# A change to a kernel

A Trainium2 kernel in raw Bass. Each change is traced through the code before it is run; then its result is given, and at the end why.

## The inputs

From the reference program:

~~~python
D_MODEL = 1024
BATCH = 1
SEQ = 256
DEPTH = 1
DEC_BATCH = 8
DEC_SEQ = 1
PAST_LEN = 2048
PAGE_SIZE = 128
D_MIX = D_MODEL
CONV_CH = D_MIX // 2
CONV_WIDTH = 31
GDN_HEADS = 4
GDN_DK = 128
GDN_DV = 128
GDN_QK = GDN_HEADS * GDN_DK
GDN_V = GDN_HEADS * GDN_DV
QKV_CH = 2 * GDN_QK + GDN_V
SHORT_CONV = 4
GDN_CHUNK = 64
N_MEM = 256
X_HEADS = 4
X_HEAD_DIM = D_MODEL // X_HEADS
N_EXPERTS = 32
TOP_K = 4
D_EXPERT = D_MODEL
SWIGLU_LIMIT = 7.0
SWIGLU_ALPHA = 1.702
NORM_EPS = 1e-6
OFF_QKV = 2 * CONV_CH
OFF_Z = OFF_QKV + QKV_CH
OFF_A = OFF_Z + GDN_V
OFF_B = OFF_A + GDN_HEADS
P_IN = OFF_B + GDN_HEADS
kernel_name = 'hymba_conformer_gdn_moe_step'
~~~

The reference program's inputs, by name, type and shape:

~~~text
x_prompt: float32 [1, 256, 1024]
mem_prompt: float32 [1, 256, 1024]
x_sample: float32 [8, 1, 1024]
state_conformer_conv: float32 [1, 8, 30, 512]
state_gdn_conv: float32 [1, 8, 3, 1536]
state_gdn: float32 [1, 8, 4, 128, 128]
cache_mem_k: float32 [1, 8, 256, 4, 256]
cache_mem_v: float32 [1, 8, 256, 4, 256]
w_in: float32 [1, 1024, 3080]
b_glu: float32 [1, 1024]
w_dw: float32 [1, 31, 512]
b_dw: float32 [1, 512]
ln_g: float32 [1, 512]
ln_b: float32 [1, 512]
w_sc: float32 [1, 4, 1536]
a_log: float32 [1, 4]
dt_bias: float32 [1, 4]
g_onorm: float32 [1, 128]
w_out: float32 [1, 1024, 1024]
g_mix: float32 [1, 1024]
g_xattn: float32 [1, 1024]
g_mem: float32 [1, 1024]
w_xq: float32 [1, 1024, 1024]
w_mk: float32 [1, 1024, 1024]
w_mv: float32 [1, 1024, 1024]
w_xo: float32 [1, 1024, 1024]
g_moe: float32 [1, 1024]
w_router: float32 [1, 1024, 32]
b_router: float32 [1, 32]
w_gu: float32 [1, 32, 1024, 2048]
b_gu: float32 [1, 32, 2048]
w_dn: float32 [1, 32, 1024, 1024]
b_dn: float32 [1, 32, 1024]
g_final: float32 [1024]
~~~

## The kernel

This version passes the check below. Parts that the changes do not touch are left out, as marked.

~~~python
import math
from contextlib import ExitStack
import concourse.bass as bass
from concourse import mybir
ALU = mybir.AluOpType
ACT = mybir.ActivationFunctionType
AX = mybir.AxisListType
F32 = mybir.dt.float32
I32 = mybir.dt.int32
U32 = mybir.dt.uint32
P = 128
def pre_moe_jobs(levels, sample_groups):
    jobs = [("x_t", c) for c in range(6)] + [("gmix",), ("x_t", 6), ("x_t", 7), ("x_root",)]
    jobs += [("qkv", 0), ("param", 0), ("param", 1), ("short_hist",), ("ab",), ("qkv", 1), ("ab_t",)]
    jobs += [("qkv", 2), ("qkv", 3)] + [("conv_hist", j) for j in range(2)]
    for f in range(4, 9):
        jobs += [("qkv", f)]
        if f == 5:
            jobs += [("decay_small",)]
        if f == 6:
            jobs += [("tail_g", 0)]
        if f == 7:
            jobs += [("row_t",)]
    jobs += [("qkv", 9), ("qkv", 10), ("tail_g", 1), ("qkv", 11)]
    jobs += [("z", 0)] + [("l2", f) for f in (4, 5, 6, 7)] + [("tail_g", 2)]
    jobs += [("decay_row", 0), ("decay_row", 1), ("beta_row", 0), ("beta_row", 1)]
    jobs += [("l2", f) for f in (0, 1, 2, 3)] + [("z", 1), ("kk", 0), ("kk", 1), ("z", 2)]
    jobs += [("inv_t", 0, 0), ("inv_t", 0, 1)]
# ... lines 29 to 31 left out
    for lv in range(1, levels):
        jobs += turned[lv] + [("inv_x", lv, 0), ("inv_x", lv, 1)]
        jobs += solved[lv] + [("inv_d", lv, 0), ("inv_d", lv, 1)]
        if lv < levels - 1:
            jobs += merged[lv] + [("inv_t", lv, 0), ("inv_t", lv, 1)]
    jobs += [("s_rd",), ("w_neg",), ("v_new", 0), ("mem_t", 0), ("mem_t", 1), ("state", 0), ("o_t", 0), ("s_vrow",)]
    jobs += [("mem_t", 2), ("mem_t", 3), ("v_new", 1), ("mem_t", 4), ("mem_t", 5), ("state", 1), ("o_t", 1)]
    jobs += [("mem_t", 6), ("mem_t", 7), ("mk", 0)]
    jobs += [("s_outer", g) for g in range(sample_groups)]
    jobs += [("mk", 1), ("mk", 2)] + [("o_norm", h) for h in range(4)] + [("mk", 3), ("ln_mean",), ("mv", 0)]
    jobs += [("mk_t", j) for j in range(4)] + [("ln_var",), ("mv", 1)]
    jobs += [("w_out", d) for d in range(8)]
    jobs += [("q_s",), ("x_norm",)] + [("xq", d) for d in range(8)]
    for t in range(2):
        jobs += [("score", t, 0), ("score", t, 1)]
# ... lines 47 to 56 stand in the diff
    (x_prompt, mem_prompt, x_sample, st_conf, st_short, st_gdn, cache_k, cache_v, w_in, b_glu, w_dw, b_dw,
     ln_g, ln_b, w_sc, a_log, dt_bias, g_onorm, w_out, g_mix, g_xattn, g_mem, w_xq, w_mk, w_mv, w_xo, g_moe,
     w_router, b_router, w_gu, b_gu, w_dn, b_dn, g_final) = a
    (y_prompt, y_sample, o_conf_p, o_short_p, o_gdn_p, o_mem_k, o_mem_v, o_conf_s, o_short_s, o_gdn_s) = outs
    TP = x_prompt.shape[1]
    TS = x_sample.shape[0]
    T = TP + TS
    D = x_prompt.shape[2]
    KT = D // P
    NT = TP // P
    H = st_gdn.shape[2]
    BH = TS * H
    E = w_gu.shape[1]
# ... lines 70 to 73 left out
    QF = w_sc.shape[2] // P
# ... lines 75 to 77 left out
    XD = cache_k.shape[4]
# ... lines 79 to 86 left out
    ROWS = [(0, 0, P), (1, P, P), (2, TP, TS)]
    with ExitStack() as ctx:
# ... lines 89 to 92 left out
        def sem(name):
            if name not in sems:
                sems[name] = ctx.enter_context(nc.semaphore(name))
            return sems[name]
        banks = ctx.enter_context(nc.psum_tensor("banks", [P, 8 * 512], F32))
        bank = [banks[:, 512 * i:512 * (i + 1)] for i in range(8)]
# ... lines 99 to 102 left out
        def ps(key):
            return bank[job(key) % 8]
        def open_bank(pe, key):
            n = job(key)
            if n >= 8:
                pe.wait_ge(sem(f"drained{n % 8}"), n // 8)
# ... lines 109 to 111 left out
        def filled(ins, key):
            ins.then_inc(sem(f"filled{job(key) % 8}"), 1)
        def drained(ins, key):
            ins.then_inc(sem(f"drained{job(key) % 8}"), 1)
        first_banks = [job(("h_tok", i)) % 8 for i in (4, 5, 0, 1)]
        def wait_filled(eng, *key):
            eng.wait_ge(sem(f"filled{job(key) % 8}"), uses(key))
        def wait_drained(eng, *key):
            eng.wait_ge(sem(f"drained{job(key) % 8}"), uses(key))
        ring = sb("ring", [P, 12, 2048])
        region_m = sb("region_m", [P, 8192])
        region_p = sb("region_p", [P, 10560])
# ... lines 124 to 127 left out
        ident = sb("ident", [P, P])
        tri = sb("tri", [P, P])
        tri_strict = sb("tri_strict", [P, P])
        ones = sb("ones", [P, P])
# ... lines 132 to 134 left out
        xT = sb("xT", [P, KT, T])
        hT = sb("hT", [P, KT, T])
        mix = sb("mix", [P, KT, T])
# ... lines 138 to 141 left out
        wab = sb("wab", [P, KT, E])
        iota_s = wab.rearrange("p k n -> p (k n)")[:, 0:2 * SLOTS]
        own_slot = wab.rearrange("p k n -> p (k n)")[:, 2 * SLOTS:2 * SLOTS + E]
        wr = carve(late, 1576, KT * E, "p (k n) -> p k n", k=KT)
# ... lines 146 to 152 left out
        qkv = carve(region_p, 3204, QF * T, "p (f t) -> p f t", f=QF)
# ... lines 154 to 189 left out
        qT = carve(region_p, 0, KT * T, "p (c t) -> p c t", c=KT)
        oT = carve(region_p, 2112, KT * T, "p (c t) -> p c t", c=KT)
# ... lines 192 to 215 left out
        x3_sq = carve(region_p, 0, KT * T)
        x3_sq_long = carve(region_p, 0, KT * T + 32 - TS)
# ... lines 218 to 225 left out
        h_tok = carve(region_p, 0, 3 * D, "p (t d) -> p t d", t=3)
# ... lines 227 to 231 left out
        mask = carve(region_p, 3392, 3 * E, "p (t e) -> p t e", t=3)
# ... lines 233 to 241 left out
        hg_rows = carve(region_p, 4904, 512)
# ... lines 243 to 355 left out
        def _(sp):
# ... lines 357 to 387 left out
            for g, (_, w, c0) in enumerate(GROUPS):
# ... lines 389 to 412 left out
                if g:
                    sp.dma_start(wslot(g), cols(w, c0)).then_inc(sem(f"group{g % 4}"), 16)
# ... lines 415 to 434 left out
            for n in (4, 5, 6, 7):
                if n == 4:
                    wait_filled(sp, "s_attn", 1)
                elif n == 6:
                    for d in range(8):
                        wait_filled(sp, "attn", d)
# ... lines 441 to 443 left out
            wait_filled(sp, "s_attn_t")
# ... lines 445 to 448 left out
            wait_drained(sp, "logits_t")
            fetch(9)
            for i in range(6):
                wait_filled(sp, "h_tok", i)
# ... lines 453 to 487 left out
        def _(pool):
            pool.memset(ones[:, :], 1.0).then_inc(sem("ones_set"), 1)
# ... lines 490 to 553 left out
            for j in range(3):
                wait_drained(pool, "tail_g", j)
                c0 = j * 512
                pool.dma_start(o_short_p[0, 0, :, c0:c0 + 512], tail_g_rows[j][0:HS, :]).then_inc(sem("tails_out"), 16)
                pool.dma_start(o_short_s[0, :, HS - 1, c0:c0 + 512], tail_g_rows[j][HS:HS + TS, :]).then_inc(
# ... lines 559 to 582 left out
            for d in range(8):
                wait_drained(pool, "attn", d)
            wait_filled(pool, "s_attn", 1)
# ... lines 586 to 590 left out
        def _(pe):
            def project(key, g, f, src, width, ready=None):
                open_bank(pe, key)
                if key == ("qkv", 0):
                    pe.wait_ge(sem("group0a"), 16)
                else:
                    pe.wait_ge(sem(f"group{g % 4}"), 16 * (g // 4 + 1))
                w = wslot(g)
                for k in range(KT):
                    if ready is not None:
                        ready(k)
                    if key == ("qkv", 0) and k == 4:
                        pe.wait_ge(sem("group0"), 16)
                    m = pe.matmul(ps(key)[:, 0:width], w[:, k, f * P:(f + 1) * P], src[:, k, 0:width],
                                  start=(k == 0), stop=(k == KT - 1))
                filled(m, key)
            def token_sums(key, sq, s, copies):
                open_bank(pe, key)
                pe.wait_ge(sem(s), 1)
                for t in range(NT):
                    pe.matmul(ps(key)[:, 2 * t:2 * t + 2], sq[:, t * P:(t + 1) * P], ones[:, 0:2], start=True, stop=True)
                for j in range(copies):
                    m = pe.matmul(ps(key)[32 * j:32 * j + 32, 2 * NT:2 * NT + 2], sq[:, TP:TP + 32], ones[:, 0:2],
# ... lines 614 to 620 stand in the diff
                for t in range(NT):
                    pe.matmul(ps(key)[:, 2 * t:2 * t + 2], sq[:, c0 + t * P:c0 + (t + 1) * P], ones[:, 0:2],
# ... lines 623 to 629 stand in the diff
                pe.wait_ge(sem("ln_sum"), n)
                filled(pe.matmul(ps(key)[:, 0:T], ones[:, :], sig[:, 0, :], start=True, stop=True), key)
            def narrow(key, w, ready):
                open_bank(pe, key)
                for k in range(KT):
                    ready(k)
                    j = k % 4
                    m = pe.matmul(ps(key)[j * E:(j + 1) * E, 0:T], w[:, k, :], hT[:, k, :], start=(k < 4),
                                  stop=(k >= 4))
                filled(m, key)
            def fold_rows(key, src, n):
                open_bank(pe, key)
                wait_drained(pe, src)
                pe.wait_ge(sem("fold"), 1)
                for t, r0, m in ROWS:
                    ins = pe.matmul(ps(key)[0:m, n * t:n * t + n], folded[:, r0:r0 + m], fold[:, 0:n], start=True,
# ... lines 646 to 652 stand in the diff
                              ones[:, :].unsqueeze(1).to_broadcast([P, r, P]), start=True, stop=True)
            pe.wait_ge(sem("ones_set"), 1)
            for key in sorted(JOB, key=JOB.get):
                kind = key[0]
# ... lines 657 to 659 left out
                if kind == "gmix":
# ... lines 661 to 663 left out
                    filled(pe.transpose(ps(key)[:, 0:8], rows[0:8, 0, :], ident[0:8, 0:8]), key)
                elif kind == "param":
# ... lines 666 to 669 left out
                    filled(pe.transpose(ps(key)[:, 0:n], rows[0:n, key[1], :], ident[0:n, 0:n]), key)
                elif kind == "x_t":
# ... lines 672 to 675 left out
                    for t, r0, m in ROWS:
                        if c == 0:
                            pe.wait_ge(sem(("x0_in", "x1_in", "xs_in")[t]), 16)
                        ins = pe.transpose(ps(key)[:, r0:r0 + m], x_tok[0:m, t, c * P:(c + 1) * P], ident[0:m, 0:m])
                    filled(ins, key)
                elif kind == "x_root":
                    open_bank(pe, key)
                    pe.wait_ge(sem("x_rs"), 1)
                    for t, r0, m in ROWS:
                        ins = pe.matmul(ps(key)[:, r0:r0 + m], x_rs[0:m, t:t + 1].to_broadcast([m, P]),
                                        ident[0:m, 0:m], start=True, stop=True)
                    filled(ins, key)
                elif kind == "short_hist":
# ... lines 689 to 691 left out
                    for f in range(QF):
                        ins = pe.transpose(ps(key)[:, f * n:(f + 1) * n], short_rows[:, f * P:(f + 1) * P],
                                           ident[0:n, 0:n])
# ... lines 695 to 700 left out
                elif kind == "qkv":
                    project(key, key[1] // 4, key[1] % 4, hT, T, lambda k: pe.wait_ge(sem("h_mix"), k + 1))
                elif kind == "z":
                    project(key, 3, key[1], hT, T)
                elif kind == "glu_b":
                    project(key, 4, key[1], hT, T)
                elif kind == "glu_a":
                    project(key, 5, key[1], hT, T)
                elif kind == "decay_small":
# ... lines 710 to 713 left out
                    for c in range(NT):
                        ins = pe.matmul(ps(key)[:, 8 + 4 * c:12 + 4 * c], ones[:, :], g_log[:, c, :], start=True,
                                        stop=True)
                    filled(ins, key)
                elif kind in ("decay_row", "beta_row"):
# ... lines 719 to 721 left out
                    filled(pe.matmul(ps(key)[:, :], ones[32 * j:32 * j + 32, :],
                                     row_blocks[32 * j:32 * j + 32].rearrange("p h n -> p (h n)"), start=True,
                                     stop=True), key)
                elif kind == "row_t":
                    open_bank(pe, key)
                    pe.wait_ge(sem("row_pad"), 1)
                    filled(pe.transpose(ps(key)[:, 0:P], row_pad.rearrange("p j r -> p (j r)"), ident[:, :]), key)
                elif kind == "l2":
# ... lines 730 to 732 left out
                    filled(pe.matmul(ps(key)[:, 0:T], ones[:, :], mix_sq[:, f, :], start=True, stop=True), key)
                elif kind in ("v_tok", "k_tok"):
# ... lines 735 to 741 left out
                    for h in range(H):
                        ins = pe.transpose(ps(key)[:, h * P:(h + 1) * P], qkv[:, f0 + h, c * P:(c + 1) * P],
                                           ident[:, :])
# ... lines 745 to 856 left out
                elif kind in ("s_krow", "s_vrow"):
# ... lines 858 to 860 left out
                    filled(pe.transpose(ps(key)[:, 0:P], src.rearrange("p j r -> p (j r)"), ident[:, :]), key)
# ... lines 862 to 890 left out
                elif kind == "mem_t":
# ... lines 892 to 894 left out
                    for t in range(2):
                        ins = pe.transpose(ps(key)[:, t * P:(t + 1) * P], mem_tok[:, t, key[1] * P:(key[1] + 1) * P],
                                           ident[:, :])
                    filled(ins, key)
                elif kind in ("mk", "mv"):
# ... lines 900 to 903 left out
                    for k in range(KT):
                        wait_drained(pe, "mem_t", k)
                        ins = pe.matmul(ps(key)[:, :], memT[:, k, t * P:(t + 1) * P], wslot(g)[:, k, :],
                                        start=(k == 0), stop=(k == KT - 1))
                    filled(ins, key)
                elif kind == "mk_t":
# ... lines 910 to 912 left out
                    for u in range(2):
                        for t in range(2):
                            ct = 2 * key[1] + u
                            ins = pe.transpose(ps(key)[:, (2 * u + t) * P:(2 * u + t + 1) * P],
                                               mk_tok[:, t, ct * P:(ct + 1) * P], ident[:, :])
                    filled(ins, key)
                elif kind == "o_norm":
# ... lines 920 to 922 left out
                    filled(pe.matmul(ps(key)[:, 0:T], ones[:, :], mix[:, h, :], start=True, stop=True), key)
                elif kind == "conv_hist":
                    open_bank(pe, key)
                    pe.wait_ge(sem("conv_rows_in"), 16)
                    for u in range(2):
                        f = 2 * key[1] + u
                        for a2 in range(2):
                            c0 = (2 * u + a2) * 120
                            ins = pe.transpose(ps(key)[:, c0:c0 + 120], conv_rows[0:120, a2, f * P:(f + 1) * P],
                                               ident[0:120, 0:120])
                    filled(ins, key)
                elif kind == "tail_g":
                    open_bank(pe, key)
                    for u in range(4):
                        wait_drained(pe, "qkv", 4 * key[1] + u)
                        ins = pe.transpose(ps(key)[0:HS + TS, u * P:(u + 1) * P],
                                           u_raw[:, 4 * key[1] + u, TP:TP + HS + TS], ident[:, :])
                    filled(ins, key)
                elif kind == "tail_c":
# ... lines 942 to 944 left out
                    for f in range(CF):
                        ins = pe.transpose(ps(key)[0:HC + TS, f * P:(f + 1) * P], glu[:, f, TP:TP + HC + TS],
                                           ident[:, :])
# ... lines 948 to 952 left out
                elif kind == "w_out":
                    if key[1] == 0:
                        pe.wait_ge(sem("mix_conv"), CF)
                        pe.wait_ge(sem("mix_gdn"), 1)
                    project(key, 9 + key[1] // 4, key[1] % 4, mix, T)
# ... lines 958 to 964 stand in the diff
                        pe.wait_ge(sem(f"group{g % 4}"), 16 * (g // 4 + 1))
                    for k in range(KT):
                        pe.wait_ge(sem("h_xattn"), k + 1)
                        for h in range(XH):
                            c0 = (h % 2) * XD
                            ins = pe.matmul(ps(key)[32 * h:32 * h + TS, 0:XD], hT[:, k, TP:T],
                                            wslot(11 + h // 2)[:, k, c0:c0 + XD], start=(k == 0), stop=(k == KT - 1))
                    filled(ins, key)
                elif kind == "score":
                    t, hp = key[1:]
                    open_bank(pe, key)
                    for j in range(4):
                        wait_drained(pe, "mk_t", j)
                        wait_drained(pe, "xq", 4 * hp + j)
                    for u in range(2):
                        h = 2 * hp + u
                        for dd in range(2):
                            ins = pe.matmul(ps(key)[:, u * NMEM:(u + 1) * NMEM], qT[:, 2 * h + dd, t * P:(t + 1) * P],
                                            mkT[:, 2 * h + dd, :], start=(dd == 0), stop=(dd == 1))
                    filled(ins, key)
                elif kind == "prob_t":
# ... lines 986 to 988 left out
                    for u in range(2):
                        for m in range(2):
                            ins = pe.transpose(ps(key)[:, (2 * u + m) * P:(2 * u + m + 1) * P],
                                               probs[:, t, 2 * hp + u, m * P:(m + 1) * P], ident[:, :])
                    filled(ins, key)
                elif kind == "attn":
# ... lines 995 to 1001 left out
                    for m in range(2):
                        ins = pe.matmul(ps(key)[:, 0:TP], mv_tok[:, m, d * P:(d + 1) * P], pT[:, h, m, :],
                                        start=(m == 0), stop=(m == 1))
                    filled(ins, key)
                elif kind == "s_score_t":
                    open_bank(pe, key)
                    pe.wait_ge(sem("k_used"), TS)
                    for m in range(2):
                        ins = pe.transpose(ps(key)[0:BH, m * P:(m + 1) * P], s_sc[:, m, :], ident[:, :])
                    filled(ins, key)
                elif kind == "s_prob_t":
                    open_bank(pe, key)
                    pe.wait_ge(sem("s_probs"), 1)
                    for m in range(2):
                        ins = pe.transpose(ps(key)[:, m * BH:(m + 1) * BH], s_pr[:, m * P:(m + 1) * P],
                                           ident[0:BH, 0:BH])
                    filled(ins, key)
                elif kind == "s_attn":
                    open_bank(pe, key)
                    wait_drained(pe, "s_prob_t")
# ... lines 1022 to 1033 left out
                elif kind == "s_attn_t":
                    open_bank(pe, key)
                    wait_drained(pe, "s_attn", 1)
                    for n in range(4):
                        ins = pe.transpose(ps(key)[:, n * P:(n + 1) * P], s_attn_rows[:, n * P:(n + 1) * P],
# ... lines 1039 to 1063 stand in the diff
                    t, hf = divmod(key[1], 2)
                    _, r0, m = ROWS[t]
                    open_bank(pe, key)
                    for u in range(4):
                        ins = pe.transpose(ps(key)[0:m, u * P:(u + 1) * P], hT[:, 4 * hf + u, r0:r0 + m], ident[:, :])
                    filled(ins, key)
                elif kind == "position":
                    open_bank(pe, key)
                    pe.wait_ge(sem("mask"), 1)
                    o = ps(key)
# ... lines 1074 to 1084 stand in the diff
                for u, rhs in ((0, rhs0), (1, rhs1)):
                    ins = pe.matmul(bank[n][u * SLOTS:(u + 1) * SLOTS, :], lhs, rhs, start=start, stop=stop)
                return ins
            def first_gather():
                for c in range(2):
                    bank_free(first_banks[c])
                for t in (2, 0, 1):
                    _, r0, m = ROWS[t]
                    for hf in range(2):
                        wait_drained(pe, "h_tok", 2 * t + hf)
                    if t == 0:
                        wait_drained(pe, "h_tok", 2)
                        wait_drained(pe, "h_tok", 3)
# ... lines 1098 to 1103 left out
                    gather_part(c, 1, False, True).then_inc(sem("gathered"), 1)
            def gather_part(c, t, start, stop):
                m = ROWS[t][2]
                for u in range(2):
# ... lines 1108 to 1122 stand in the diff
                for t, r0, m in ROWS[0:NT]:
                    ins = halves(2, sel[0:m, t, :], h_tok[0:m, t, 0:512], h_tok[0:m, t, 512:1024], t == 0, t == NT - 1)
                ins.then_inc(sem("gathered"), 1)
            def turn(n, dst_bank, s):
                for c in range(4):
                    ins = pe.transpose(bank[dst_bank][:, c * P:(c + 1) * P], n[:, c * P:(c + 1) * P], ident[:, :])
                ins.then_inc(sem(s), 1)
            def turn_gathered(i):
                pe.wait_ge(sem("hg_rows_ready"), i + 3)
                pe.wait_ge(sem("hg_ready"), i + 2)
                turn(hg_rows, 3, "hg_t")
            def turn_gates(i, n=6):
                pe.wait_ge(sem("gsel_ready"), i + 1)
                for t, r0, m in ROWS:
                    ins = pe.transpose(bank[n][:, r0:r0 + m], gsel[0:m, t, :], ident[0:m, 0:m])
# ... lines 1138 to 1141 left out
            def add_bias(n, r, start):
                b = bias_sb[r * E:(r + 1) * E, :]
                for u, rhs in enumerate((b[:, 0:512], b[:, 512:D]) if r == 2 else line_halves(b)):
                    pe.matmul(bank[n][u * SLOTS:(u + 1) * SLOTS, :], one_hot[r * E:(r + 1) * E, :], rhs, start=start,
                              stop=False)
            def scatter(i, part):
                if part == 0:
                    pe.wait_ge(sem("scat_sb"), i + 1)
                    pe.wait_ge(sem("y_ready"), i + 1)
                for n in range(4 * part, 4 * part + 4):
# ... lines 1152 to 1154 left out
                        pe.wait_ge(sem("gu_read"), i + 2)
                    if n >= 4:
                        pe.wait_ge(sem("scat_added"), 8 * i + (n - 2))
                    pe.matmul(bank[SCATTER_BANKS[n % 4]][:, 0:T], y_rows[u * SLOTS:(u + 1) * SLOTS, c * P:(c + 1) * P],
# ... lines 1159 to 1166 stand in the diff
                pe.wait_ge(sem("gu_read"), i + 1)
                pe.wait_ge(sem("scat_added"), 8 * i + 1)
            def rows_in(i):
                pe.wait_ge(sem("hg_ready"), i + 3)
            def wait_piece(q, u, where, s):
                n = PIECES * u + s
                if where == "first":
# ... lines 1174 to 1176 left out
                else:
                    j = n % NSLOT
                    if where == "last":
                        pe.wait_ge(sem(f"piece{j}"), landed_last(q, n))
# ... lines 1181 to 1190 stand in the diff
                    w = piece_cols(j, 2 * v * D, 2 * (v + 1) * D)
                    for g in range(2):
                        ins = halves(g, x_k, *line_halves(w[:, g * D:(g + 1) * D]),
                                     s == 0 and v == 0, s == 3 and v == 1)
                ins.then_inc(sem("piece_used"), 1)
# ... lines 1196 to 1201 left out
            def second_weights(q, u, where, pieces=(4, 5)):
                pe.wait_ge(sem("act_t_ready"), UNROLL * q + u + 1)
                for s in pieces:
                    j = wait_piece(q, u, where, s)
# ... lines 1206 to 1210 left out
            def item(q, u, where):
                i = UNROLL * q + u
                place_free(i)
                if where == "first" and q == 0 and u == 0:
# ... lines 1215 to 1224 stand in the diff
                biases(i)
                weights(q, u, where, 3)
                gather(i + 1)
                scatter(i, 0)
# ... lines 1229 to 1232 left out
                second_weights(q, u, where)
# ... lines 1234 to 1245 left out
            def residual_rows(t, hf):
                _, r0, m = ROWS[t]
                for k in range(4):
                    pe.matmul(final[t][:, hf * 512 + k * P:hf * 512 + (k + 1) * P], xT[:, 4 * hf + k, r0:r0 + P],
                              ident[:, :], start=(k == 0), stop=False)
            def residual_sample():
                pe.wait_ge(sem("xs_pad"), 2)
                for d in range(KT):
                    j, c = divmod(d, 2)
                    pe.matmul(final_s[32 * j:32 * (j + 1), c * P:(c + 1) * P], xs_pad[:, d, :], ident[:, :],
                              start=(c == 0), stop=False)
            def scatter_rows(t, stop, c0=0, c1=512):
                _, r0, m = ROWS[t]
                for hf in range(2):
                    ins = pe.matmul(final[t][:, hf * 512 + c0:hf * 512 + c1],
                                    scat[hf * SLOTS:(hf + 1) * SLOTS, r0:r0 + P],
                                    y_rows[hf * SLOTS:(hf + 1) * SLOTS, c0:c1], start=False, stop=stop)
                if stop:
                    ins.then_inc(sem("final_rows"), 1)
            def scatter_sample(stop):
                for j in range(4):
                    hf, c = divmod(j, 2)
                    ins = pe.matmul(final_s[32 * j:32 * j + TS, :], scat[hf * SLOTS:(hf + 1) * SLOTS, TP:T],
# ... lines 1269 to 1273 left out
            weights(last_quad, u, "last", 0)
            weights(last_quad, u, "last", 1)
            for hf in range(2):
                residual_rows(0, hf)
            weights(last_quad, u, "last", 2)
            turn_gates(last, 4)
            biases(last)
            weights(last_quad, u, "last", 3)
# ... lines 1282 to 1285 left out
            def turn_half(h, dst_bank):
                for c in range(2 * h, 2 * h + 2):
                    ins = pe.transpose(bank[dst_bank][:, c * P:(c + 1) * P], act_rows[:, c * P:(c + 1) * P],
                                       ident[:, :])
# ... lines 1290 to 1324 left out
        def _(act):
# ... lines 1326 to 1341 left out
            def gain_and_square(kind, d, gain, sq, h_sem, sq_sem):
# ... lines 1343 to 1345 left out
                else:
                    act.mul(hT[:, d, :], xT[:, d, :], pcol(gain, d)).then_inc(sem(h_sem), 1)
# ... lines 1348 to 1361 left out
            for c in range(2, 8):
                wait_filled(act, "x_t", c)
                drained(act.copy(xT[:, c, :], ps(("x_t", c))[:, 0:T]), ("x_t", c))
# ... lines 1365 to 1376 left out
            def silu_qkv(f):
                act.wait_ge(sem("qkv_conv"), f + 1)
                act.activation(qkv[:, f, :], qkv[:, f, :], ACT.Silu).then_inc(sem("qkv_silu"), 1)
            def tail_g(j):
                wait_filled(act, "tail_g", j)
                drained(act.copy(tail_g_rows[j], ps(("tail_g", j))[0:HS + TS, :]), ("tail_g", j))
            for f in range(QF):
                wait_filled(act, "qkv", f)
                drained(act.copy(u_raw[:, f, HS:HS + T], ps(("qkv", f))[:, 0:T]), ("qkv", f))
# ... lines 1386 to 1389 left out
                if f == 4:
                    for j in range(2):
                        wait_filled(act, "conv_hist", j)
                        drained(act.copy(conv_hist[:, 2 * j:2 * j + 2].rearrange("p f b j -> p (f b j)"),
# ... lines 1394 to 1396 left out
                if 2 <= f < 2 * H + 2:
                    act.wait_ge(sem("qkv_silu"), f - 1)
                    act.activation(mix_sq[:, f - 2, :], qkv[:, f - 2, :], ACT.Square).then_inc(sem("qk_sq"), 1)
            def z_copy(i):
                wait_filled(act, "z", i)
                drained(act.copy(zg[:, i, :], ps(("z", i))[:, 0:T]), ("z", i))
# ... lines 1403 to 1424 left out
            for c in range(NT):
                wait_filled(act, "beta_row", c)
                drained(act.copy(beta_row[c].rearrange("p h n -> p (h n)"), ps(("beta_row", c))[:, :]),
# ... lines 1428 to 1439 left out
            for key in order[JOB[("inv_t", 0, 0)]:JOB[("mk", 0)]]:
                if key[0] in ("inv_x", "inv_t"):
# ... lines 1442 to 1444 left out
                    if lv > MASKED or (key[0] == "inv_t" and lv == MASKED):
                        b = slice(HB, P) if key[0] == "inv_x" else slice(0, HB)
                        ins = act.copy(half[c][b].rearrange("p h n -> p (h n)"), ps(key)[b, 0:H * HB])
                    else:
                        for b in LOWER if lv == MASKED else [slice(0, P)]:
                            ins = act.copy(quarter[c][b].rearrange("p h n -> p (h n)"), ps(key)[b, 0:H * QB])
# ... lines 1451 to 1455 left out
                elif key[0] == "tail_c":
                    wait_filled(act, "tail_c")
                    drained(act.copy(tail_rows[0:HC + TS, :], ps(("tail_c",))[0:HC + TS, :]), ("tail_c",))
                elif key[0] == "s_krow":
                    wait_filled(act, "s_krow")
                    drained(act.copy(k_row, ps(("s_krow",))[:, 0:P]), ("s_krow",))
                elif key[0] == "s_decay":
# ... lines 1463 to 1465 left out
                    drained(act.copy(s_beta, ps(("s_decay",))[:, BH:2 * BH]), ("s_decay",))
                elif key[0] == "s_read":
                    m = key[1]
                    wait_filled(act, "s_read", m)
                    drained(act.copy(s_prod[m], ps(("s_read", m))[:, :]), ("s_read", m))
# ... lines 1471 to 1473 left out
                elif key[0] == "v_new":
                    c = key[1]
                    wait_filled(act, "v_new", c)
                    drained(act.copy(v_new[c].rearrange("p h n -> p (h n)"), ps(("v_new", c))[:, :]), ("v_new", c))
# ... lines 1478 to 1515 left out
            for j in range(4):
                wait_filled(act, "mk_t", j)
                drained(act.copy(mkT[:, 2 * j:2 * j + 2, :].rearrange("p a b -> p (a b)"), ps(("mk_t", j))[:, :]),
# ... lines 1519 to 1531 left out
            wait_filled(act, "q_s")
            for h in range(XH):
                ins = act.mul(q_s[:, h * XD:(h + 1) * XD], ps(("q_s",))[32 * h:32 * h + TS, 0:XD],
                              x2_rs[32 * h:32 * h + TS, 2:3])
            drained(ins, ("q_s",))
# ... lines 1537 to 1543 stand in the diff
                    for u in range(2):
                        h = 2 * hp + u
                        ins = act.activation(probs[:, t, h, :], ps(("score", t, hp))[:, u * NMEM:(u + 1) * NMEM],
                                             ACT.Exp, scale=x2_rs[:, t:t + 1], bias=nmx[:, 4 * t + h:4 * t + h + 1],
                                             accum_out=ssum[:, 4 * t + h:4 * t + h + 1])
# ... lines 1549 to 1555 left out
            for t in range(2):
                for hp in range(2):
                    wait_filled(act, "prob_t", t, hp)
                    drained(act.copy(pT[:, 2 * hp:2 * hp + 2, :, t * P:(t + 1) * P],
                                     ps(("prob_t", t, hp))[:, :].rearrange("p (h u t) -> p h u t", h=2, u=2)),
                            ("prob_t", t, hp))
            wait_filled(act, "s_attn", 0)
            drained(act.copy(s_attn_rows, ps(("s_attn", 0))[:, :]), ("s_attn", 0))
            for d in range(8):
                gain_and_square("xo", d, "moe", x3_sq, "h_moe", "x3_sq")
            wait_filled(act, "logits")
            drained(act.copy(folded, ps(("logits",))[:, 0:T]), ("logits",))
            wait_filled(act, "moe_norm")
            link(act.activation(x3_rs, ps(("moe_norm",))[:, 0:6:2], ACT.Ln, bias=eps_t[:, 0:1], scale=1.0 / D))
            drained(act.activation(x3_rs, x3_rs, ACT.Exp, scale=-0.5), ("moe_norm",))
            wait_drained(act, "moe_norm")
            for i in (4, 5, 0, 1, 2, 3):
                t, hf = divmod(i, 2)
                m = ROWS[t][2]
                wait_filled(act, "h_tok", i)
                drained(act.mul(h_tok[0:m, t, hf * 512:(hf + 1) * 512].rearrange("p (v q) -> p v q", v=4),
                                ps(("h_tok", i))[0:m, :].rearrange("p (q v) -> p v q", v=4),
                                x3_rs[0:m, t:t + 1]), ("h_tok", i))
# ... lines 1579 to 1582 left out
            def scatter_matrix(i, n):
                act.wait_ge(sem("scat_t"), i + 1)
                act.copy(scat, bank[n][:, 0:T]).then_inc(sem("scat_sb"), 1)
            def gathered_rows(i):
                act.wait_ge(sem("gathered"), i + 2)
                act.copy(hg_rows, bank[2][:, :]).then_inc(sem("hg_rows_ready"), 1)
            def gathered_columns(i, n):
                act.wait_ge(sem("hg_t"), i + 2)
                act.copy(hg.rearrange("p c (u s) -> p (c u) s", u=2)[:, :, 0:n],
                         bank[3][:, :].rearrange("p (c s) -> p c s", s=SLOTS)[:, :, 0:n]).then_inc(sem("hg_ready"), 1)
            for c in range(2):
                act.wait_ge(sem("gathered"), c + 1)
# ... lines 1595 to 1601 stand in the diff
            act.preload_act_table(ACT.Sigmoid)
            act.wait_ge(sem("routed"), 3)
            last = act.value_load(last_item_i[0:1, 0:1], min_val=E - 1, max_val=5 * E - 1)
            def sigmoid(i):
                act.wait_ge(sem("glu_clipped"), i + 1)
                act.activation(sg, xg, ACT.Sigmoid, scale=1.702).then_inc(sem("sigmoid"), 1)
            def act_columns(i, n):
                act.wait_ge(sem("act_turned"), i + 1)
                act.copy(act_t.rearrange("p c m -> p (c m)"), bank[n][:, :]).then_inc(sem("act_t_ready"), 1)
            with act.Fori(0, last) as i:
# ... lines 1612 to 1617 left out
                act.copy(y_rows, bank[5][:, :]).then_inc(sem("y_ready"), 1)
# ... lines 1619 to 1623 left out
            for h, n in ((0, 4), (1, 1)):
                act.wait_ge(sem("act_turned"), last + h + 1)
                act.copy(act_t[:, 2 * h:2 * h + 2, :].rearrange("p c m -> p (c m)"),
                         bank[n][:, h * 256:(h + 1) * 256]).then_inc(sem("act_t_ready"), 1)
# ... lines 1628 to 1630 left out
            for c in range(2):
                act.copy(y_rows[:, c * 256:(c + 1) * 256], bank[5][:, c * 256:(c + 1) * 256]).then_inc(
# ... lines 1633 to 1644 left out
            final_root(bank[4][:, 0:1], 2)
# ... lines 1646 to 1652 left out
        def _(dve):
# ... lines 1654 to 1658 left out
            def add_squares(sq, k, s, last=KT - 1):
                dve.wait_ge(sem(f"{s}_sq"), k + 1)
                ins = dve.tensor_tensor(sq[:, 0:T], sq[:, 0:T], sq[:, k * T:(k + 1) * T], ALU.add)
                if k < last:
                    link(ins)
                else:
                    ins.then_inc(sem(f"{s}_sum"), 1)
# ... lines 1666 to 1687 left out
            for c in range(8):
                wait_drained(dve, "x_t", c)
                ins = dve.scalar_tensor_tensor(out=hT[:, c, :], in0=xT[:, c, :], scalar=pcol("mix", c),
# ... lines 1691 to 1696 left out
            dve.tensor_reduce(fold, ident[:, :].rearrange("p (c n) -> p n c", n=E), AX.X, ALU.add).then_inc(
# ... lines 1698 to 1713 left out
            def conv_short(f):
                wait_drained(dve, "qkv", f)
# ... lines 1716 to 1774 left out
            def unit_vectors(n, fs):
                dve.wait_ge(sem("inv_len"), n)
                for f in fs:
                    dve.tensor_tensor(qkv[:, f, :], qkv[:, f, :], inv_len[:, f, :], ALU.mult).then_inc(
# ... lines 1779 to 1847 left out
            for key in order[JOB[("inv_t", 0, 0)]:JOB[("w_neg",)]]:
# ... lines 1849 to 1851 left out
                if key == ("inv_x", 2, 0):
                    dve.tensor_tensor(s_kq.rearrange("p (b h) -> p h b", b=TS), qkv[:, 0:H, TP:T],
                                      qkv[:, H:2 * H, TP:T], ALU.mult).then_inc(sem("s_kq"), 1)
                    dve.tensor_tensor(q_g[1], q_g[1], qkv[:, 0:H, P:2 * P], ALU.mult).then_inc(sem("q_g"), 1)
# ... lines 1856 to 1921 left out
            drained(dve.tensor_tensor(mix[:, H:2 * H, TP:T], s_o.rearrange("p (b h) -> p h b", b=TS),
# ... lines 1923 to 1978 left out
            for d in range(8):
                add_to_x("w_out", d)
                if d >= 2:
                    add_squares(x2_sq, d - 1, "x2")
            add_squares(x2_sq, 7, "x2")
# ... lines 1984 to 2018 left out
            wait_filled(dve, "s_prob_t")
            dve.wait_ge(sem("s_pT_zero"), 1)
            for m in range(2):
                for b in range(TS):
                    c = m * BH + b * XH
                    ins = dve.tensor_copy(s_pT[:, m, b, b * XH:(b + 1) * XH], ps(("s_prob_t",))[:, c:c + XH])
            drained(ins, ("s_prob_t",))
# ... lines 2026 to 2037 stand in the diff
                for e in range(2):
                    h = 2 * q + e
# ... lines 2040 to 2045 stand in the diff
            dve.memset(xl, 0.0).then_inc(sem("gu_read"), 1)
            dve.memset(act_t, 0.0).then_inc(sem("scat_added"), 1)
            for d in range(8):
                add_to_x("xo", d)
                if d == KT - 1:
                    wait_drained(dve, "xo", d)
# ... lines 2052 to 2058 stand in the diff
            link(dve.memset(key8, -1e38))
            link(dve.memset(lg[:, :, E:E + 4], -1e38))
            wait_filled(dve, "logits_t")
            wait_drained(dve, "moe_norm")
            for t, _, m in ROWS:
                ins = dve.scalar_tensor_tensor(out=lg[0:m, t, 0:E], in0=ps(("logits_t",))[0:m, t * E:(t + 1) * E],
                                               scalar=x3_rs[0:m, t:t + 1], in1=br_bc[0:m, :], op0=ALU.mult,
                                               op1=ALU.add)
            drained(ins, ("logits_t",))
            wait_drained(dve, "logits_t")
# ... lines 2069 to 2073 left out
            dve.tensor_tensor(mask, lg_rep[:, :, 0:E], lg[:, :, 0:E], ALU.not_equal).then_inc(sem("mask"), 1)
            dve.wait_ge(sem("mask"), 1)
            dve.wait_ge(sem("sample_slots"), 2)
            dve.tensor_tensor(posm[:, 2, :], own_slot[:, :], mask[:, 2, :], ALU.mult)
# ... lines 2078 to 2080 left out
            drained(dve.scalar_tensor_tensor(out=posm[:, 0:2, :], in0=pp[:, 0:2 * E].rearrange("p (t e) -> p t e", t=2),
                                             scalar=1.0, in1=mask[:, 0:2, :], op0=ALU.add, op1=ALU.mult), ("position",))
# ... lines 2083 to 2093 left out
            def add_rows(i):
                for n in range(8):
                    d = ADD_ORDER[n]
                    dve.wait_ge(sem("scattered"), 8 * i + (n + 1))
                    dve.tensor_tensor(xT[:, d, :], xT[:, d, :], bank[SCATTER_BANKS[n % 4]][:, 0:T], ALU.add).then_inc(
# ... lines 2099 to 2105 left out
            link(dve.tensor_tensor(gate, gate, mask, ALU.mult))
# ... lines 2107 to 2112 left out
            wait_filled(dve, "count")
            drained(dve.tensor_reduce(cmax[:, 0:1], ps(("count",))[:, 0:E], AX.X, ALU.max), ("count",))
            wait_drained(dve, "count")
# ... lines 2116 to 2123 left out
            def activate(i):
                dve.wait_ge(sem("piece_used"), PIECES * i + 4)
                dve.tensor_scalar(xg, bank[0][:, :], 7.0, None, ALU.min).then_inc(sem("glu_clipped"), 1)
                dve.tensor_scalar(xl, bank[1][:, :], 7.0, -7.0, ALU.min, ALU.max).then_inc(sem("gu_read"), 1)
# ... lines 2128 to 2135 left out
            def activate_last(i):
# ... lines 2137 to 2141 left out
                def clip_gate(h):
                    ins = dve.tensor_scalar(packed(xg, h), half(bank[0][:, :], h), 7.0, None, ALU.min)
                    ins.then_inc(sem("glu_clipped"), 1)
                def line(h):
                    link(dve.tensor_scalar(packed(xl, h), half(bank[1][:, :], h), 7.0, -7.0, ALU.min, ALU.max))
# ... lines 2147 to 2176 left out
            dve.tensor_copy(xs_pad[:, :, 0:TS], xT[:, :, TP:T]).then_inc(sem("xs_pad"), 1)
# ... lines 2178 to 2210 left out
~~~

## The check

Each version is built for the chip and then run in the instruction-level simulator with its race detector on. The run must end, and the outputs must be finite and agree with the reference within bounds. A version can fail by a data race, a semaphore race, a deadlock, NaN or inf, wrong values, a read of memory that it has not written, or a refusal by the build. The simulator fills memory that was never written with NaN and refuses most reads of bytes that still belong to an earlier tile.

## Change 1, to the kernel above

~~~diff
--- before.py
+++ after.py
@@ -47,10 +47,10 @@
     jobs += [("mv", 2), ("s_score_t",), ("mv", 3)]
     for t in range(2):
         jobs += [("prob_t", t, 0), ("prob_t", t, 1)]
-    jobs += [("s_prob_t",), ("attn", 0), ("attn", 1), ("s_attn", 0)] + [("attn", d) for d in range(2, 7)]
-    jobs += [("s_attn", 1), ("attn", 7), ("s_attn_t",)]
+    jobs += [("s_prob_t",), ("attn", 0), ("attn", 1), ("s_attn", 0)] + [("attn", d) for d in range(2, 6)]
+    jobs += [("s_attn", 1), ("attn", 6), ("s_attn_t",), ("attn", 7)]
     jobs += [("xo", d) for d in range(8)]
-    jobs += [("logits",), ("moe_norm",), ("logits_t",)] + [("h_tok", i) for i in (4, 5, 0, 1, 2, 3)]
+    jobs += [("moe_norm",), ("logits",), ("logits_t",)] + [("h_tok", i) for i in (4, 5, 0, 1, 2, 3)]
     jobs += [("position",), ("count",)]
     return jobs
 def bass_hymba_step(nc, a, outs):
@@ -614,7 +614,7 @@
                                   start=True, stop=True)
                 filled(m, key)
             def last_token_sums(key, sq, part):
-                c0 = part * (KT - 1) * T
+                c0 = (0, KT - 2, KT - 1)[part] * T
                 zeros = tri_strict[:, 0:1].to_broadcast([P, 2 * NT + 2])
                 if part == 0:
                     pe.matmul(ps(key)[:, 0:2 * NT + 2], ones[:, :], zeros, start=True, stop=False)
@@ -623,7 +623,7 @@
                               start=False, stop=False)
                 pe.matmul(ps(key)[0:32, 2 * NT:2 * NT + 2], sq[:, c0 + TP:c0 + TP + 32], ones[:, 0:2],
                           start=False, stop=False)
-                if part == 1:
+                if part == 2:
                     filled(pe.matmul(ps(key)[:, 0:2 * NT + 2], ones[:, :], zeros, start=False, stop=True), key)
             def column_sums(key, n):
                 open_bank(pe, key)
@@ -646,7 +646,7 @@
                                     stop=True)
                 filled(ins, key)
             BUSY = {("x_t", 0): (4, 4), ("x_t", 2): (1, 1), ("x_t", 4): (1, 1), ("x_t", 6): (1, 1), ("x_root",): (3, 1),
-                    ("qkv", 0): (4, 1), ("xo", 0): (1, 4)}
+                    ("qkv", 0): (4, 1)}
             def stay_busy(dst, n, r=4):
                 for _ in range(n):
                     pe.matmul(dst[:, 0:r * P].rearrange("p (r n) -> p r n", r=r), ones[:, :],
@@ -958,7 +958,7 @@
                 elif kind == "x_norm":
                     token_sums(key, x2_sq, "x2_sum", 4)
                 elif kind == "xq":
-                    project(key, 11 + key[1] // 4, key[1] % 4, hT, T)
+                    project(key, 11 + key[1] // 4, key[1] % 4, hT, TP)
                 elif kind == "q_s":
                     open_bank(pe, key)
                     for g in (11, 12):
@@ -1039,25 +1039,23 @@
                                            ident[:, :])
                     filled(ins, key)
                 elif kind == "xo":
-                    if key[1] == 0:
-                        for d in range(8):
-                            wait_drained(pe, "attn", d)
-                        wait_drained(pe, "s_attn_t")
-                    project(key, 14 + key[1] // 4, key[1] % 4, oT, T)
+                    wait_drained(pe, "s_attn_t")
+                    project(key, 14 + key[1] // 4, key[1] % 4, oT, T, lambda k: wait_drained(pe, "attn", k))
                 elif kind == "moe_norm":
                     open_bank(pe, key)
-                    pe.wait_ge(sem("x3_sum"), 2)
+                    pe.wait_ge(sem("x3_sum"), 1)
                     last_token_sums(key, x3_sq_long, 0)
-                    pe.wait_ge(sem("x3_sq"), KT)
-                    last_token_sums(key, x3_sq_long, 1)
                 elif kind == "logits":
                     pe.wait_ge(sem("wr_in"), 32)
                     def chunk_ready(k):
                         if k == KT - 1:
-                            pe.wait_ge(sem("x3_sum"), 1)
+                            pe.wait_ge(sem("x3_sum"), 2)
                         else:
                             pe.wait_ge(sem("h_moe"), k + 1)
                     narrow(key, wr, chunk_ready)
+                    for part in (1, 2):
+                        pe.wait_ge(sem("x3_sq"), KT - 2 + part)
+                        last_token_sums(("moe_norm",), x3_sq_long, part)
                 elif kind == "logits_t":
                     fold_rows(key, "logits", E)
                 elif kind == "h_tok":
@@ -1074,11 +1072,6 @@
                     pe.matmul(o[:, 0:E], tri_strict[:, :], mask[:, 0, :], start=True, stop=True)
                     pe.matmul(o[:, E:2 * E], ones[:, :], mask[:, 0, :], start=True, stop=False)
                     filled(pe.matmul(o[:, E:2 * E], tri_strict[:, :], mask[:, 1, :], start=False, stop=True), key)
-                elif kind == "count":
-                    open_bank(pe, key)
-                    o = ps(key)
-                    pe.matmul(o[:, 0:E], ones[:, :], mask[:, 0, :], start=True, stop=False)
-                    filled(pe.matmul(o[:, 0:E], ones[:, :], mask[:, 1, :], start=False, stop=True), key)
             def bank_free(n):
                 pe.wait_ge(sem(f"drained{n}"), (N_PRE - 1 - n) // 8 + 1)
             def halves(n, lhs, rhs0, rhs1, start, stop):
@@ -1108,15 +1101,19 @@
                     ins = pe.matmul(bank[first_banks[c]][u * SLOTS:(u + 1) * SLOTS, 0:256], sel[0:m, t, :],
                                     h_tok[0:m, t, u * 512 + c * 256:u * 512 + (c + 1) * 256], start=start, stop=stop)
                 return ins
-            def first_turn():
-                for c in range(2):
-                    bank_free(first_banks[2 + c])
-                    pe.wait_ge(sem("hg_rows_ready"), c + 2)
-                    pe.wait_ge(sem("hg_ready"), 1)
-                    for k in range(2):
-                        ins = pe.transpose(bank[first_banks[2 + c]][:, k * P:(k + 1) * P],
-                                           hg_rows[:, (2 * c + k) * P:(2 * c + k + 1) * P], ident[:, :])
-                    ins.then_inc(sem("hg_t"), 1)
+            def counts():
+                open_bank(pe, ("count",))
+                o = ps(("count",))
+                pe.matmul(o[:, 0:E], ones[:, :], mask[:, 0, :], start=True, stop=False)
+                filled(pe.matmul(o[:, 0:E], ones[:, :], mask[:, 1, :], start=False, stop=True), ("count",))
+            def first_turn(c):
+                bank_free(first_banks[2 + c])
+                pe.wait_ge(sem("hg_rows_ready"), c + 2)
+                pe.wait_ge(sem("hg_ready"), 1)
+                for k in range(2):
+                    ins = pe.transpose(bank[first_banks[2 + c]][:, k * P:(k + 1) * P],
+                                       hg_rows[:, (2 * c + k) * P:(2 * c + k + 1) * P], ident[:, :])
+                ins.then_inc(sem("hg_t"), 1)
             def gather(i):
                 pe.wait_ge(sem("sel_ready"), i + 1)
                 pe.wait_ge(sem("hg_rows_ready"), i + 2)
@@ -1159,8 +1156,9 @@
                               scat[u * SLOTS:(u + 1) * SLOTS, :], start=True, stop=True).then_inc(
                         sem("scattered"), 1)
             first_gather()
-            first_turn()
-            for n in range(8):
+            counts()
+            first_turn(0)
+            for n in (0, 1):
                 if n not in first_banks:
                     bank_free(n)
             def place_free(i):
@@ -1181,10 +1179,12 @@
                     elif s % 2 == 0:
                         pe.wait_ge(sem(f"piece{j}"), landed(q, n))
                 return j
-            def weights(q, u, where, s):
+            def weights(q, u, where, s, halfway=None):
                 j = wait_piece(q, u, where, s)
                 n = PIECES * u + s
                 for v in range(2):
+                    if v == 1 and halfway is not None:
+                        halfway()
                     if where == "last" and n == LAST_GU and v == 1:
                         pe.wait_ge(sem("last_half"), 16)
                     x_k = hg[:, 2 * (s % 2) + v, (s // 2) * SLOTS:(s // 2 + 1) * SLOTS]
@@ -1215,10 +1215,15 @@
                     pe.wait_ge(sem("hg_ready"), 2)
                 else:
                     rows_in(i)
-                weights(q, u, where, 0)
                 if where == "first" and q == 0 and u == 0:
+                    weights(q, u, where, 0, lambda: first_turn(1))
+                    for n in range(2, 8):
+                        if n not in first_banks:
+                            bank_free(n)
                     rows_in(0)
                     pe.wait_ge(sem("biases_in"), 16 * 3)
+                else:
+                    weights(q, u, where, 0)
                 for s in range(1, 3):
                     weights(q, u, where, s)
                 turn_gates(i)
@@ -1537,7 +1542,7 @@
             act.wait_ge(sem("s_state_out"), 32)
             for d in range(8):
                 wait_filled(act, "xq", d)
-                drained(act.copy(qT[:, d, :], ps(("xq", d))[:, 0:T]), ("xq", d))
+                drained(act.copy(qT[:, d, 0:TP], ps(("xq", d))[:, 0:TP]), ("xq", d))
             for t in range(2):
                 for hp in range(2):
                     act.wait_ge(sem("neg_max"), 2 * t + hp + 1)
@@ -1595,7 +1600,6 @@
                 act.wait_ge(sem("hg_rows_ready"), c + 1)
                 act.copy(hg_rows[:, c * 256:(c + 1) * 256], bank[first_banks[c]][:, 0:256]).then_inc(
                     sem("hg_rows_ready"), 1)
-            for c in range(2):
                 act.wait_ge(sem("hg_t"), c + 1)
                 act.copy(hg[:, 2 * c:2 * c + 2, :].rearrange("p c m -> p (c m)"), bank[first_banks[2 + c]][:, 0:256]).then_inc(
                     sem("hg_ready"), 1)
@@ -2026,12 +2030,12 @@
             def attn_rows(d):
                 wait_filled(dve, "attn", d)
                 drained(dve.tensor_copy(oT[:, d, 0:TP], ps(("attn", d))[:, 0:TP]), ("attn", d))
-            for d in range(7):
+            for d in range(6):
                 attn_rows(d)
             wait_filled(dve, "s_attn", 1)
             wait_drained(dve, "s_attn", 0)
             drained(dve.tensor_tensor(s_attn_rows, s_attn_rows, ps(("s_attn", 1))[:, :], ALU.add), ("s_attn", 1))
-            attn_rows(7)
+            attn_rows(6)
             wait_filled(dve, "s_attn_t")
             v = ps(("s_attn_t",))[:, :].rearrange("p (e u m q b h) -> p e u m q b h", e=2, u=2, m=2, q=2, b=TS)
             for q in range(2):
@@ -2040,6 +2044,7 @@
                     ins = dve.tensor_reduce(oT[:, 2 * h:2 * h + 2, TP:T], v[:, e, :, :, q, :, h].rearrange(
                         "p u m b -> p u b m"), AX.X, ALU.add)
             drained(ins, ("s_attn_t",))
+            attn_rows(7)
             dve.memset(y_rows, 0.0).then_inc(sem("y_ready"), 1)
             dve.memset(hg_rows, 0.0).then_inc(sem("hg_rows_ready"), 1)
             dve.memset(hg, 0.0).then_inc(sem("hg_ready"), 1)
@@ -2052,7 +2057,8 @@
                     dve.tensor_scalar(hT[:, d, :], xT[:, d, :], pcol("moe", d), None, ALU.mult).then_inc(
                         sem("x3_sum"), 1)
                 if d >= 2:
-                    add_squares(x3_sq, d - 1, "x3", KT - 2)
+                    if d < KT - 1:
+                        add_squares(x3_sq, d - 1, "x3", KT - 3)
             dve.memset(lg, 0.0)
             link(dve.memset(sel[:, 2, :], 0.0))
             link(dve.tensor_copy(sel[0:TS, 2, RANKED:SLOTS], ident[0:TS, 0:TS]))
~~~

### Trace

1. Hunks in the diff's order.
 a. Job list: `s_attn 1` goes before `attn 6`, `s_attn_t` before `attn 7`, `moe_norm` before `logits`. Bank numbers of those jobs move.
 b. `last_token_sums`: three parts, at blocks 0, `KT - 2`, `KT - 1` of `sq`; the closing matmul moves to part 2.
 c. `BUSY`: the `("xo", 0)` entry goes.
 d. `xq`: width T becomes TP.
 e. `xo`: per-chunk waits on `attn`; `moe_norm` keeps part 0 only; `logits` takes parts 1 and 2; `x3_sum` values swap.
 f. `count` leaves the PE loop for `counts()`; `first_turn` is split by c; `bank_free` calls are split.
 g. `weights` gains `halfway`; the first item uses it.
 h. ACT: `qT` copy narrowed; the two first-gather loops are merged.
 i. DVE: `attn_rows` order; `add_squares` ends at `KT - 3`, skipped at d = 7.

2. Attention order. PE issues attn 0, 1, s_attn 0, attn 2..5, s_attn 1, attn 6, s_attn_t, attn 7. DVE takes `for d in range(6)`, then `s_attn 1`, `attn_rows(6)`, `s_attn_t`, `attn_rows(7)`. The DVE order equals the PE order among its own jobs, so no cycle arises. DVE's `wait_drained(dve, "s_attn", 0)` is met by ACT's copy. PE's `s_attn_t` waits on s_attn 1 drained, which DVE issues before waiting for attn 6. SP's waits on `s_attn 1` and on every `attn` are met without `xo`. This place closes.

3. `xo`. `project` opens the bank, then calls `ready(k)`, which is `wait_drained(pe, "attn", k)`, before reading `oT[:, k, 0:T]`. The sample columns `TP:T` come from the s_attn_t reduction, covered by `wait_drained(pe, "s_attn_t")` at each xo. Both writers of chunk k are waited for. Removing the `BUSY` entry removes filler matmuls from the visible table only.

4. `xq` at width TP. Is `qT[:, :, TP:T]` read anywhere? `score` reads `qT[..., t * P:(t + 1) * P]` for t = 0, 1, so columns 0 to 255 only; `q_s` makes the sample queries from `hT`. ACT copies 0:TP out of 0:TP. Closed among the printed readers.

5. `x3_sum`. With KT = 8, DVE runs `add_squares(x3_sq, d - 1, "x3", KT - 3)` for d = 2..6, so k = 1..5. k = 5 equals last and increments `x3_sum` to 1 at d = 6. At d = 7 the `hT` multiply makes it 2. Both increments come from DVE, whose queue the Trainium skill calls strict FIFO. PE waits for 1 before part 0 and, in `chunk_ready(7)`, for 2 before reading `hT[:, 7, :]`. The meanings match their new values. Block 0 then holds squares 0..5; parts 1 and 2 add blocks 6 and 7. The arithmetic is complete.

6. The moe_norm group stays open in its own bank while `logits` fills the next bank. Part 0 starts the group over `0:2 * NT + 2`; later parts use `start=False`; part 2 closes and increments filled. The two jobs are adjacent, so their banks differ, and `first_mm` clears bits only in its own bank. ACT waits for logits filled, then moe_norm filled, in that PE order. No cycle.

7. Exact columns of the three parts. TP = 256, TS = 8, T = 264. Each part reads `sq[:, c0 + TP:c0 + TP + 32]`, which is 32 columns although only 8 sample columns remain in the block, so 24 columns spill into what follows.
 Part 0: c0 = 0, reads 256..287; 264..287 are block 1. `x3_sum` ≥ 1 follows DVE's waits on `x3_sq` ≥ 2 up to 6, so block 1 is complete.
 Part 1: c0 = 6 × 264 = 1584, reads 1840..1871; 1848..1871 are the first 24 columns of block 7.
 Part 2: c0 = 1848, reads 2104..2135; 2112..2135 are the tail that `x3_sq_long` (`KT * T + 32 - TS` = 2136) includes.

8. Is block 7 finished when part 1 reads it? PE waits `pe.wait_ge(sem("x3_sq"), KT - 2 + part)`, which is 7 for part 1. Block k is complete at `x3_sq` = k + 1, as `add_squares` states with `dve.wait_ge(sem(f"{s}_sq"), k + 1)`. So 7 covers blocks 0..6, and block 7 needs 8. PE waits for 8 only before part 2.

9. Does another wait order it? Block 7 comes from ACT's `gain_and_square("xo", 7, ..., x3_sq, ..., "x3_sq")`, the call carrying the eighth increment; part of its body is left out. Before part 1, PE also waited for `x3_sum` ≥ 2. That increment is DVE's `hT[:, 7, :]` multiply, after `wait_drained(dve, "xo", 7)`; its source is `xT`, and neither line waits for ACT's square. DVE's former wait on a later square has gone too: its last `x3_sq` wait is now for 6. `open_bank` for moe_norm and logits waits on the drains of jobs eight earlier, xo 0 and xo 1. So no printed edge joins ACT's eighth square to PE's part 1 read. ACT squares from the updated `xT` chunk 7 while PE needs only DVE's work on that chunk; the two may overlap.

10. Does the spill affect values? The extra columns land in output rows 8..31 of `ps(key)[0:32, ...]`, while ACT's consumer for the sample rows needs only 0..7. The values would survive, but the bytes at 1848..1871 are read by PE and written by ACT with nothing between. The earlier version read spill only from block 1 and the tail past block 7, so it lacked this overlap.

11. First gather. ACT now does, per c: gathered, hg_rows copy, wait `hg_t` c + 1, hg copy. PE: both gathers, counts, `first_turn(0)` (hg_rows_ready 2), item wait hg_ready 2, v = 0 of weights reading hg chunk 0, `first_turn(1)` (hg_rows_ready 3), then v = 1 reading chunk 1, then `rows_in(0)` for hg_ready 3. Each wait has an earlier supplier, so no cycle here. The last eight jobs are the six h_tok, position and count, in distinct banks, so the gather's banks are not count's.

12. Two places cannot be settled. Whether `sel` for the first gather is made before DVE's `wait_filled(dve, "count")` lies in left-out lines. Whether `first_banks[3]` is bank 0 or 1 depends on the total job count, also partly left out. Neither carries the verdict.

13. Weighing: the missing order between ACT's write of x3_sq block 7 and PE's part 1 spill read is established by printed counts (wait 7, need 8) and is met in the pre-MoE phase, ahead of step 12's questions. The forecast is a data race in `x3_sq`.

Verdict before the run: it fails with a data race (chance of passing: 7 in 100).

### Result

The version failed with a data race.

~~~text
RaceCondition: Single-core race (core 0)
READ(region_p) without proper synchronization with prior op WRITE(region_p) which is Activation instruction #216, but this READ is only synchronized with Activation instructions through #215.
Prior Instruction I-5516 : ACT Activation wait:S[drained5]>=25 out=[dt.float32@region_p_set+1848:[[10560, 128], [1, 264]]] in=[dt.float32@xT_set+1848:[[2112, 128], [1, 264]], 0, 1, 0] func=ActivationFunctionType.Square  update:S[x3_sq]++1
Current Instruction I-2776 :  PE Matmult out=[dt.float32@banks_set+3076:[[4096, 32], [1, 2]]] in=[dt.float32@ones_set:[[128, 128], [1, 2]], dt.float32@region_p_set+1840:[[10560, 128], [1, 32]]] start_tensor_calc=False stop_tensor_calc=False tile_size=(128, 32) tile_position=(0, 0) 
~~~

## Trying a fix

Steps 7 to 9 found this: Activation #216 writes `region_p` from 1848, while I-2776 reads 32 columns from 1840, ordered only through #215. The repair must stop part 1 reading block 7; narrowing to `TS` keeps its early start, which a longer wait would lose.

~~~diff
--- before.py
+++ after.py
@@ -622,5 +622,5 @@
                     pe.matmul(ps(key)[:, 2 * t:2 * t + 2], sq[:, c0 + t * P:c0 + (t + 1) * P], ones[:, 0:2],
                               start=False, stop=False)
-                pe.matmul(ps(key)[0:32, 2 * NT:2 * NT + 2], sq[:, c0 + TP:c0 + TP + 32], ones[:, 0:2],
+                pe.matmul(ps(key)[0:TS, 2 * NT:2 * NT + 2], sq[:, c0 + TP:c0 + T], ones[:, 0:2],
                           start=False, stop=False)
                 if part == 2:
~~~

Part 1 now ends at column 1847, inside block 6, which its wait for 7 covers. The opening matmul has written zeros to all 128 rows, so rows 8 to 31 stay finite and rows 0 to 7 keep their sums. `scatter_sample` already accumulates into `TS` rows. The remaining risk is a hidden fault in the first gather, above all `counts()` standing after a gather whose `sel` is made in left-out lines. It likely precedes the count. Chance of passing: 83 in 100.

The patched version passed the check.

The run confirms that the race is gone and that the simulator accepts an M of `TS` inside the open group; the patched version was not run on a chip. The patch cures the fault: PE no longer reads the bytes that ACT may still be writing. It adds no wait and gives up no part of the change. It narrows parts 0 and 2 as well, which no run showed to be needed. That `sel` precedes the count was a guess at left-out lines.

## Why change 1 failed

The rule is the message's: a read needs proper synchronization with the prior write, for every column of the access pattern and not just the useful ones. The kernel's own convention makes a block of squares complete at its number plus one. Before the change, the spill of part 0 fell in a block that `x3_sum` covered, and part 1 waited for `KT` before it read the last block.

On a chip the overlap could disturb only output rows 8 to 31, because each row depends on its own column. The printed uses of the sample scale take rows `0:m`, with m = TS = 8. So likely only the checker objects (not run on a chip).

The trace in hindsight. Steps 7, 8 and 9 decided it, and they hold. Step 9 rested partly on the left-out body of `gain_and_square`; the message confirms that ACT's square waits on `drained5` and increments `x3_sq`. Step 12's bank doubt is settled: likely `xo 7` is in bank 5 and `moe_norm` in bank 6, so the four first banks are 1, 2, 3 and 4, and `first_banks[3]` is bank 4. Step 12's other doubt, `sel` before `count`, is settled for the simulator by the patched version, which keeps that code and passes. Neither doubt was a fault.

To carry over. When a reduction over packed blocks is split into more parts, add up each part's full read width, padding columns included, and check that the writer of every block which that width reaches is ordered before the read.
